# A change to a kernel

A Trainium2 kernel in Tile. Each change is traced through the code before it is run; then its result is given, and at the end why.

## The inputs

From the reference program:

~~~python
D_MODEL = 1024
BATCH = 1
SEQ = 512
DEPTH = 2
CHUNK = 64
HEAD_DIM = 64
QBLOCK = 128
ROPE_THETA = 10000.0
EPS = 1e-6
NEG = -1e30
A_HEADS = 8
IDX_HEADS = 4
IDX_DIM = 64
IDX_TOPK_MAX = 256
B_HEADS = 8
B_PAST_CHUNKS = 8
B_REL_CLIP = 256
C_HEADS = 8
D_HEADS = 8
D_KV_HEADS = 2
D_GROUP = D_HEADS // D_KV_HEADS
D_WINDOW = 128
D_WINDOW_CHUNKS = -(-D_WINDOW // CHUNK)
D_FF = 2816
CONV_WIDTH = 3
N_EVEN = (DEPTH + 1) // 2
N_ODD = DEPTH // 2
EVEN_SPLITS = (A_HEADS * HEAD_DIM, A_HEADS * HEAD_DIM, A_HEADS * HEAD_DIM,
               IDX_HEADS * IDX_DIM, IDX_DIM, IDX_HEADS,
               B_HEADS * HEAD_DIM, B_HEADS * HEAD_DIM, B_HEADS * HEAD_DIM)
ODD_SPLITS = (C_HEADS * HEAD_DIM, C_HEADS * HEAD_DIM, C_HEADS * HEAD_DIM, C_HEADS,
              D_HEADS * HEAD_DIM, D_KV_HEADS * HEAD_DIM, D_KV_HEADS * HEAD_DIM)
EVEN_IN = sum(EVEN_SPLITS)
ODD_IN = sum(ODD_SPLITS)
EVEN_OUT = (A_HEADS + B_HEADS) * HEAD_DIM
_drawn_inputs = setup_inputs
def setup_inputs(seed: int = 0) -> dict:
    key = jax.random.key(seed)
    ks = jax.random.split(key, 17)
    f32 = jnp.float32
    nrm = lambda k, shape, s: jax.random.normal(k, shape, f32) * s
    return {
        'x': nrm(ks[0], (BATCH, SEQ, D_MODEL), 1.0),
        'norm_mix_g': 1.0 + nrm(ks[1], (DEPTH, D_MODEL), 0.1),
        'norm_ffn_g': 1.0 + nrm(ks[2], (DEPTH, D_MODEL), 0.1),
        'norm_out_g': 1.0 + nrm(ks[3], (D_MODEL,), 0.1),
        'even_w_in': nrm(ks[4], (N_EVEN, D_MODEL, EVEN_IN), D_MODEL ** -0.5),
        'even_w_out': nrm(ks[5], (N_EVEN, EVEN_OUT, D_MODEL), EVEN_OUT ** -0.5),
        'idx_k_ln_g': 1.0 + nrm(ks[6], (N_EVEN, IDX_DIM), 0.1),
        'idx_k_ln_b': nrm(ks[7], (N_EVEN, IDX_DIM), 0.02),
        'rel_bias': nrm(ks[8], (N_EVEN, B_HEADS, 2 * B_REL_CLIP + 1), 0.5),
        'odd_w_in': nrm(ks[9], (N_ODD, D_MODEL, ODD_IN), D_MODEL ** -0.5),
        'odd_w_out': nrm(ks[10], (N_ODD, ODD_OUT, D_MODEL), ODD_OUT ** -0.5),
        'forget_b': jax.random.uniform(ks[11], (N_ODD, C_HEADS), f32, 1.0, 5.0),
        'sinks': nrm(ks[12], (N_ODD, D_HEADS), 1.0),
        'ffn_w_up': nrm(ks[13], (DEPTH, D_MODEL, 2 * D_FF), D_MODEL ** -0.5),
        'ffn_conv_w': nrm(ks[14], (DEPTH, CONV_WIDTH, 2 * D_FF), CONV_WIDTH ** -0.5),
        'ffn_conv_b': nrm(ks[15], (DEPTH, 2 * D_FF), 0.02),
        'ffn_w_down': nrm(ks[16], (DEPTH, D_FF, D_MODEL), D_FF ** -0.5),
    }
def setup_inputs(seed=0):
    import zlib
    import numpy as np
    out = dict(_drawn_inputs(seed))
    spreads = {}
    factors = {'idx_k_ln_b': 4.264, 'sinks': 8.0}
    for name, (base, spread) in spreads.items():
        noise = np.random.default_rng([zlib.crc32(name.encode()), seed]).standard_normal(out[name].shape)
        drawn = base * np.exp(spread * noise) if base else spread * noise
        out[name] = jnp.asarray(drawn.astype(out[name].dtype))
    for name, factor in factors.items():
        out[name] = (out[name] * factor).astype(out[name].dtype)
    return out
~~~

## The kernel

This version passes the check below. Parts that the changes do not touch are left out, as marked.

~~~python
from contextlib import ExitStack
import numpy as np
import concourse.bass as bass
import concourse.tile as tile
from concourse import mybir
from concourse.masks import make_identity
from concourse._compat import with_exitstack
F32 = mybir.dt.float32
F32R = mybir.dt.float32r
AF = mybir.ActivationFunctionType
OP = mybir.AluOpType
PSUM = bass.MemoryType.PSUM
D = 1024
SEQ = 512
NT = SEQ // 128
KD = D // 128
HD = 64
# ... lines 18 to 20 left out
BIG = 1e30
TOPK = 128
NC_FF = 2 * NFF
def stream_plan():
    plan = []
    for g in range(4):
        plan.append(("i", g))
    for g in range(4):
        plan.append(("vB", g))
    for p in range(4):
        plan.append(("qB", p))
        plan.append(("kB", p))
    for nm in ("A1", "vA", "A2"):
        for g in range(4):
            plan.append((nm, g))
    for half in ("oB", "oA"):
        for n in range(2):
            for g in range(2):
                plan.append((half, n, g))
    plan += ffn_plan(0)
    for g in range(4):
        plan.append(("d", g))
    for g in range(4):
        plan.append(("vC", g))
    for p in range(4):
        plan.append(("qC", p))
        plan.append(("kC", p))
    for g in range(4):
        plan.append(("qD", g))
    for half in ("oC", "oD"):
        for n in range(2):
            for g in range(2):
                plan.append((half, n, g))
    plan += ffn_plan(1)
    return plan
def ffn_plan(layer):
    plan = []
    for j in range(NFF):
        plan.append(("g", layer, j))
        plan.append(("u", layer, j))
    for n in range(2):
        for g in range(NFF // 2):
            plan.append(("w", layer, n, g))
    return plan
PLAN = stream_plan()
WIDE = [k for k in PLAN if k[0] not in ("i", "d")]
WIDE_AT = {k: i for i, k in enumerate(WIDE)}
NI = 324
ND = 264
@with_exitstack
def trunk(ctx, tc, a, out):
    nc = tc.nc
    cp = ctx.enter_context(tc.tile_pool(name="const", bufs=1))
    hp = ctx.enter_context(tc.tile_pool(name="resid", bufs=1))
    xp = ctx.enter_context(tc.tile_pool(name="xt", bufs=1))
    wp = ctx.enter_context(tc.tile_pool(name="wts", bufs=4))
    sp = ctx.enter_context(tc.tile_pool(name="scr", bufs=2))
    smp = ctx.enter_context(tc.tile_pool(name="small", bufs=8))
    acc = ctx.enter_context(tc.tile_pool(name="acc", bufs=4, space=PSUM))
    ps2 = ctx.enter_context(tc.tile_pool(name="ps2", bufs=2, space=PSUM))
    def bank(tag, shape=(128, 512)):
        pool = acc if tag == "acc" else ps2
        return pool.tile(list(shape), F32, name=tag, tag=tag)
    h = [hp.tile([128, D], F32, name=f"h{t}") for t in range(NT)]
    for t in range(NT):
        nc.sync.dma_start(h[t], a["x"][t * 128:(t + 1) * 128, :])
    ident = cp.tile([128, 128], F32, name="ident")
# ... lines 88 to 96 stand in the diff
            self.ready = {}
        def issue(self):
            key = PLAN[self.pos]
            self.pos += 1
            if key[0] == "i":
                src, w = a["w_i"][key[1]], 2 * NI
            elif key[0] == "d":
                src, w = a["w_d"][key[1]], 2 * ND
            else:
                src, w = a["w"][WIDE_AT[key]], 1024
            raw = wp.tile([128, 1024], F32, name="raw", tag="raw", bufs=2)
            nc.sync.dma_start(raw[:, :w], src)
            hi = wp.tile([128, 1024], F32R, name="whi", tag="whi")
# ... lines 110 to 112 left out
            self.ready[key] = (hi, lo)
        def ahead(self, n):
            while len(self.ready) < n and self.pos < len(PLAN):
                self.issue()
        def get(self, key, ncol):
            while key not in self.ready:
                self.issue()
            hi, lo = self.ready.pop(key)
# ... lines 121 to 126 stand in the diff
        nc.tensor.matmul(o, ll, rh, start=False, stop=stop)
    xT = [xp.tile([128, KD, SEQ], F32R, name=f"xT{i}") for i in range(2)]
    def hilo(dh, dl, src):
        nc.scalar.activation(dh, src, AF.Copy)
        nc.vector.tensor_tensor(dl, src, dh.bitcast(F32), OP.subtract)
    def load_gain(i):
        g = cp.tile([128, D], F32, name="gain", tag="gain")
        nc.sync.dma_start(g, a["gains"][i:i + 1, :].partition_broadcast(128))
        return g
    epsc = cp.tile([128, 1], F32, name="epsc")
    nc.vector.memset(epsc, EPS)
    def inv_root(dst, v):
        nc.scalar.activation(dst, v, AF.Sqrt, bias=epsc)
        nc.vector.reciprocal(dst, dst)
    def normed(t, g):
        xn = sp.tile([128, D], F32, name="scr", tag="scr")
        ms = smp.tile([128, 1], F32, name="ms", tag="s1")
        nc.scalar.activation(xn, h[t], AF.Square, scale=1.0 / 32.0, accum_out=ms)
        rs = smp.tile([128, 1], F32, name="rs", tag="s1")
# ... lines 146 to 165 stand in the diff
        def piece(t):
            if t == 0:
                hold["w"] = [W.get((name, g), ncol) for g in range(4)]
            tok_piece(hold["w"], t, ncol, evac)
        return [lambda t=t: piece(t) for t in range(NT)]
    def chan_tile(key):
        W.ahead(2)
        wh, wl = W.get(key, 128)
# ... lines 174 to 179 stand in the diff
        t1, t2 = tmp[:, 0, :nh], tmp[:, 1, :nh]
        c = ropeC[:, t, which, :]
        s = ropeS[:, t, which, :]
        if len(c.shape) == 2:
            c = c[:, None, :].to_broadcast([128, nh, HD])
            s = s[:, None, :].to_broadcast([128, nh, HD])
            nc.vector.tensor_tensor(t1, src, c, OP.mult)
            nc.vector.tensor_tensor(t2[:, :, 0:32], src[:, :, 32:64], s[:, :, 0:32], OP.mult)
            nc.vector.tensor_tensor(t2[:, :, 32:64], src[:, :, 0:32], s[:, :, 32:64], OP.mult)
        else:
            n2 = nh // 2
            c = c[:, :, None, :].to_broadcast([128, 2, n2, HD])
            s = s[:, :, None, :].to_broadcast([128, 2, n2, HD])
# ... lines 193 to 195 left out
            nc.vector.tensor_tensor(v1, sv, c, OP.mult)
            nc.vector.tensor_tensor(v2[:, :, :, 0:32], sv[:, :, :, 32:64], s[:, :, :, 0:32], OP.mult)
            nc.vector.tensor_tensor(v2[:, :, :, 32:64], sv[:, :, :, 0:32], s[:, :, :, 32:64], OP.mult)
        for d in (dst if isinstance(dst, list) else [dst]):
            nc.gpsimd.tensor_tensor(d, t1, t2, OP.add)
    def add_resid(t, n, o):
        hs = h[t][:, n * 512:(n + 1) * 512]
# ... lines 203 to 228 stand in the diff
        Ls = [P[:, 64 * i * (i + 1):64 * (i + 1) * (i + 2)] for i in range(NT)]
        for i in range(NT):
            w = 128 * (i + 1)
            s = bank("s")[:, :w]
            q0, q1 = [qk[r0:r0 + 64, b, 0, i * 128:w] for b in range(2)]
            k0, k1 = [qk[r0:r0 + 64, b, 1, 0:w] for b in range(2)]
            mm3(s, q0, q1, k0, k1, True, True)
            L = Ls[i]
            nc.vector.tensor_tensor_reduce(out=L, in0=s, in1=bias[i], scale=1.0, scalar=3e38,
                                           op0=OP.add, op1=OP.min, accum_out=nm[:, i:i + 1])
            nc.scalar.activation(L, L, AF.Exp, scale=-1.0, bias=nm[:, i:i + 1],
                                 accum_out=sm[:, i:i + 1])
        rs = smp.tile([128, NT], F32, name="rs4", tag="s4")
        nc.vector.reciprocal(rs, sm)
# ... lines 243 to 252 stand in the diff
                where[j] = off
                for i in range(j, NT):
                    nc.tensor.transpose(pt[:, off:off + 128], Ls[i][:, j * 128:(j + 1) * 128], ident)
                    off += 128
            th = mp.tile([128, 512], F32R, name="PTh", tag="PTh", bufs=3)
            tl = mp.tile([128, 512], F32R, name="PTl", tag="PTl", bufs=3)
# ... lines 259 to 271 stand in the diff
        Y = job["pair"]["Y"]
        r = slice(64 * e, 64 * e + 64)
        nc.scalar.activation(Y[r], o[64 * (1 - e):64 * (1 - e) + 64], AF.Copy)
        nc.vector.tensor_tensor(Y[r], o[r], Y[r], OP.add)
        if e == 1:
            y = job["pair"]["y"] = mp.tile([128, 2, 512], F32R, name="yT", tag="yT", bufs=5 if ybufs == 2 else 4)
            hilo(y[:, 0], y[:, 1], Y)
    def evac_v(VS, nh):
        def f(t, o):
            ov = o.rearrange("p (h d) -> p h d", h=nh)
            hilo(VS[:, t, :, 0, :], VS[:, t, :, 1, :], ov)
        return f
    def chan_pair(mp, qkey, kkey, store):
        def q():
            qk = mp.tile([128, 2, 2, SEQ], F32R, name="qk", tag="qk", bufs=3)
            store["qk"] = qk
            o = chan_tile(qkey)
            nc.scalar.activation(qk[:, 0, 0], o, AF.Copy, scale=-0.125)
            nc.vector.scalar_tensor_tensor(qk[:, 1, 0], o, -0.125, qk[:, 0, 0].bitcast(F32),
                                           op0=OP.mult, op1=OP.subtract)
        def k():
            qk = store["qk"]
            o = chan_tile(kkey)
            hilo(qk[:, 0, 1], qk[:, 1, 1], o)
        return [q, k]
    gain = load_gain(0)
    W.ahead(1)
# ... lines 299 to 309 stand in the diff
            raw = mp.tile([128, 5, HD], F32, name="ir", tag="Y", bufs=2)
            nc.scalar.activation(raw[:, 0:4].rearrange("p a d -> p (a d)"), o[:, 0:256], AF.Copy)
            nc.vector.tensor_copy(wi[:, t, :], o[:, 320:324])
            st6 = smp.tile([128, 6], F32, name="st6", tag="s6")
            mv = smp.tile([128, 2], F32, name="mv", tag="s2")
            nc.vector.bn_stats(st6, o[:, 256:320])
            nc.vector.bn_aggr(mv, st6)
            rstd = smp.tile([128, 1], F32, name="rstd", tag="s1")
            inv_root(rstd, mv[:, 1:2])
            kk = raw[:, 4]
# ... lines 320 to 336 stand in the diff
        work = {}
        def idx_scores(i):
            w = 128 * (i + 1)
            wk = mp.tile([128, w], F32, name=f"wk{i}", tag=f"wk{i}")
            work[i] = wk
            tmp = mp.tile([128, 2, 512], F32, name="P", tag="P", bufs=2)
            for hh in range(4):
                r0 = 64 * (hh % 2)
                s = bank("s")[:, :w]
                mm3(s, iq[r0:r0 + 64, 0, hh // 2, i * 128:w], iq[r0:r0 + 64, 1, hh // 2, i * 128:w],
                    ik[r0:r0 + 64, 0, 0, 0:w], ik[r0:r0 + 64, 1, 0, 0:w], True, True)
                rl = tmp[:, hh % 2, :w]
                nc.scalar.activation(rl, s, AF.Relu)
                if hh == 0:
                    nc.vector.tensor_scalar(wk, rl, wi[:, i, 0:1], 0.0, op0=OP.mult, op1=OP.add)
                else:
                    nc.vector.scalar_tensor_tensor(wk, rl, wi[:, i, hh:hh + 1], wk, op0=OP.mult, op1=OP.add)
            nc.gpsimd.memset(wk[0:64, w - 64:w], -BIG)
        def topk(i):
# ... lines 356 to 360 left out
            nc.vector.tensor_scalar(wk, wk, -2e38, BIG, op0=OP.is_gt, op1=OP.mult)
            nc.gpsimd.memset(wk[0:64, 128 * i + 64:128 * i + 128], BIG)
        def bias_b(hh):
            def f():
                T = mp.tile([128, 512], F32, name="T", tag="T", bufs=2)
                nc.gpsimd.dma_start(T, a["relb"][hh])
                nc.gpsimd.tensor_scalar(T, T, -1.0, 1.0, op0=OP.mult, op1=OP.mult)
                nc.gpsimd.memset(T[0:64, 448:512], BIG)
                return [T[:, 384 - 128 * i:512] for i in range(NT)]
            return f
        pairs = [{} for _ in range(8)]
        VA = {}
        qkA = {}
        def evac_vA(t, o):
            if t == 0:
                VA["t"] = mp.tile([128, NT, 8, 2, HD], F32R, name="VS", tag="VS", bufs=1)
            evac_v(VA["t"], 8)(t, o)
        def evac_A(half):
            def f(t, o):
# ... lines 380 to 395 stand in the diff
        for i in range(1, NT):
            idx_scores(i)
        fills = []
        for p in range(1, 4):
            fills += chan_pair(mp, ("qB", p), ("kB", p), pairs[p])
        fills += tok_group("A1", 512, evac_A(0))
        fill_b = [fills[n:n + 1] for n in range(6)] + [fills[6:8], fills[8:10]]
        fv = tok_group("vA", 512, evac_vA)
        f2 = tok_group("A2", 512, evac_A(1))
        fill_a = [fv, f2[:2], f2[2:3], f2[3:]]
        items = [("B", hh, fill_b[hh]) for hh in range(8)] + \
                [("A", hh, fill_a[hh] if hh < 4 else []) for hh in range(8)]
# ... lines 408 to 439 stand in the diff
            fp = st.enter_context(tc.tile_pool(name=f"ffn{layer}", bufs=1))
            cw = fp.tile([128, NC_FF, 4], F32, name="cw")
            nc.gpsimd.dma_start(cw, a["conv"][layer])
            act = [fp.tile([128, 2, SEQ], F32R, name=f"act{j}") for j in range(NFF)]
            def conv(o, c, dst):
                nc.scalar.activation(dst, o, AF.Identity, scale=cw[:, c, 2:3], bias=cw[:, c, 3:4])
                nc.vector.scalar_tensor_tensor(dst[:, 1:], o[:, :SEQ - 1], cw[:, c, 1:2], dst[:, 1:],
# ... lines 447 to 458 stand in the diff
            for n in range(2):
                os_ = [bank("acc") for t in range(NT)]
                tail = NFF // 2 - (3 if n == 1 else 0)
                for g in range(tail):
                    W.ahead(2)
                    wh, wl = W.get(("w", layer, n, g), 512)
                    for t in range(NT):
                        for k in range(2):
                            kk = 2 * g + k
                            mm3(os_[t], act[kk][:, 0, t * 128:(t + 1) * 128], act[kk][:, 1, t * 128:(t + 1) * 128],
                                wh[:, k, :], wl[:, k, :], kk == 0, kk == NFF - 1)
                rest = [W.get(("w", layer, n, g), 512) for g in range(tail, NFF // 2)]
                for t in range(NT):
                    for g in range(tail, NFF // 2):
                        wh, wl = rest[g - tail]
                        for k in range(2):
# ... lines 475 to 480 stand in the diff
    gain2 = {}
# ... lines 482 to 488 stand in the diff
        fb = cp.tile([128, 8], F32, name="fb")
        nc.gpsimd.dma_start(fb, a["forget_b"].partition_broadcast(128))
        nsink = cp.tile([128, 8], F32, name="nsink")
        sink = cp.tile([128, 8], F32, name="sink")
        nc.gpsimd.dma_start(sink, a["sinks"].partition_broadcast(128))
        nc.vector.tensor_scalar(nsink, sink, -1.0, None, op0=OP.mult)
        dmask = mp.tile([128, 256], F32, name="dmask")
        nc.vector.memset(dmask, 0.0)
        nc.vector.memset(dmask[0:64, 192:256], BIG)
        nc.vector.memset(dmask[64:128, 0:64], BIG)
        tri = mp.tile([128, SEQ], F32R, name="tri", tag="yT", bufs=4)
        trif = mp.tile([128, SEQ], F32, name="trif", tag="Y")
        nc.gpsimd.memset(trif, 1.0)
        nc.gpsimd.affine_select(out=trif, in_=trif, pattern=[[1, SEQ]], compare_op=OP.is_ge, fill=0.0,
                                base=0, channel_multiplier=-1)
        nc.vector.tensor_copy(tri, trif)
        kdT = mp.tile([128, 2, SEQ], F32R, name="kdT")
        VD = mp.tile([128, NT, 2, 2, HD], F32R, name="VD")
        zf = cp.tile([128, NT, 8], F32, name="zf")
# ... lines 508 to 518 stand in the diff
        lf = cp.tile([128, NT, 8], F32, name="lf")
        nc.vector.tensor_scalar(e1, zf, -1.0, None, op0=OP.mult)
        nc.vector.tensor_tensor(e1, e1, zf, OP.min)
        nc.scalar.activation(e1, e1, AF.Exp)
        nc.scalar.activation(e1, e1, AF.Ln, bias=1.0)
        nc.vector.tensor_scalar(lf, zf, 0.0, None, op0=OP.min)
        nc.vector.tensor_tensor(lf, lf, e1, OP.subtract)
        lfh = cp.tile([128, 2, NT, 8], F32R, name="lfh")
        nc.vector.tensor_copy(lfh[:, 0], lf)
        nc.vector.tensor_tensor(lfh[:, 1], lf, lfh[:, 0].bitcast(F32), OP.subtract)
# ... lines 529 to 534 stand in the diff
                nc.tensor.matmul(pf[:, j * 128:], lfh[:, b, j, :], tri[:, :512 - 128 * j],
                                 start=(j == 0 and b == 0), stop=(j == NT - 1 and b == 1))
        FT = mp.tile([8, SEQ], F32, name="FT", tag="Y")
        FTh = mp.tile([40, SEQ], F32R, name="FTh")
        nc.vector.memset(FTh.bitcast(F32), 0.0)
# ... lines 540 to 552 stand in the diff
            def f():
                sel = mp.tile([40, 128], F32R, name="sel", tag="sel", bufs=2)
                nc.vector.tensor_tensor(sel, ident[:40, hh:hh + 1].to_broadcast([40, 128]),
                                        ident[:40, 32 + hh:33 + hh].to_broadcast([40, 128]), OP.add)
                pb = bank("tp")
                nc.tensor.matmul(pb, sel, FTh, start=True, stop=True)
                gs = []
                Gt = mp.tile([128, 1280], F32, name="G", tag="G")
                for i in range(NT):
                    w = 128 * (i + 1)
                    G = Gt[:, 64 * i * (i + 1):64 * (i + 1) * (i + 2)]
                    nc.scalar.activation(G, pb[:, :w], AF.Identity, bias=nF[:, i, hh:hh + 1])
                    dg = G[:, i * 128:w]
                    nc.gpsimd.affine_select(out=dg, in_=dg, pattern=[[-1, 128]], compare_op=OP.is_ge,
                                            fill=BIG, base=0, channel_multiplier=1)
                    gs.append(G)
                return gs
            return f
        for f in chan_pair(mp, ("qC", 0), ("kC", 0), pairs[0]):
            f()
        fills = []
        for p in range(1, 4):
            fills += chan_pair(mp, ("qC", p), ("kC", p), pairs[p])
        qd = {}
        def evac_qd(t, o):
# ... lines 578 to 605 stand in the diff
            k0 = (i - 1) * 128 if i else 0
            r0 = 64 * g
            nm = smp.tile([128, 4], F32, name="nm", tag="s4")
            sm = smp.tile([128, 4], F32, name="sm", tag="s4")
            P = mp.tile([128, 4, 256], F32, name="P", tag="P", bufs=2)
            Ls = [P[:, 0:2], P[:, 2:4]]
            for hh in range(2):
                s = bank("s", (128, 2, 256))
                L = Ls[hh]
                for e in range(2):
                    j = 2 * hh + e
                    qt = qd[hh]
                    mm3(s[:, e, :nk], qt[r0:r0 + 64, 0, e, i * 128:(i + 1) * 128],
                        qt[r0:r0 + 64, 1, e, i * 128:(i + 1) * 128],
                        kdT[r0:r0 + 64, 0, k0:k0 + nk], kdT[r0:r0 + 64, 1, k0:k0 + nk], True, True)
                for e in range(2):
                    j = 2 * hh + e
# ... lines 623 to 625 left out
                    nc.scalar.activation(L[:, e, :nk], L[:, e, :nk], AF.Exp, scale=-1.0, bias=nm[:, j:j + 1],
                                         accum_out=sm[:, j:j + 1])
            es = smp.tile([128, 4], F32, name="es", tag="s4")
            nc.vector.tensor_tensor(es, nm, sink[:, 4 * g:4 * g + 4], OP.add)
            nc.scalar.activation(es, es, AF.Exp)
            nc.vector.tensor_tensor(sm, sm, es, OP.add)
            rs = smp.tile([128, 4], F32, name="rs4", tag="s4")
            nc.vector.reciprocal(rs, sm)
            for j in range(4):
# ... lines 635 to 643 stand in the diff
                    nc.tensor.transpose(pt[:, j, :], Ls[j // 2][:, j % 2, n * 128:(n + 1) * 128], ident)
# ... lines 645 to 650 stand in the diff
            r = slice(64 * g, 64 * g + 64)
            nc.scalar.activation(Yd[r], o[64 * (1 - g):64 * (1 - g) + 64], AF.Copy)
            nc.vector.tensor_tensor(Yd[r], o[r], Yd[r], OP.add)
# ... lines 654 to 663 stand in the diff
        pend = None
# ... lines 665 to 678 stand in the diff
            gain2["g"] = load_gain(4)
        xn = normed(t, gain2["g"])
        nc.sync.dma_start(out[t * 128:(t + 1) * 128, :], xn)
    ffn(1, after1)
def _layout(inp):
    f = {k: np.ascontiguousarray(v) for k, v in inp.items()}
    w0, w1 = f["even_w_in"][0], f["odd_w_in"][0]
    wo0, wo1 = f["even_w_out"][0], f["odd_w_out"][0]
    up, dn = f["ffn_w_up"], f["ffn_w_down"]
    qa, ka, va, qi, ki, wi, qb, kb, vb = [int(v) for v in np.cumsum([0, 512, 512, 512, 256, 64, 4, 512, 512])]
    qc, kc, vc, fc, qd, kd, vd = [int(v) for v in np.cumsum([0, 512, 512, 512, 8, 512, 128])]
# ... lines 690 to 692 left out
    def chan(w, c0):
        return w[:, c0:c0 + 128].reshape(KD, 128, 128).transpose(1, 0, 2).reshape(128, 1024)
    def r(c0, n):
        return np.arange(c0, c0 + n)
    dperm = np.concatenate([r(64 * (4 * g + j), 64) for j in range(4) for g in range(2)])
    wo1d = wo1[512:][dperm]
    def one(key):
        nm = key[0]
        if nm == "vB":
            return tok(w0, key[1], r(vb, 512))
        if nm == "qB":
            return chan(w0, qb + 128 * key[1])
        if nm == "kB":
            return chan(w0, kb + 128 * key[1])
        if nm == "vA":
            return tok(w0, key[1], r(va, 512))
        if nm in ("A1", "A2"):
            o = 0 if nm == "A1" else 256
            return tok(w0, key[1], np.concatenate([r(qa + o, 256), r(ka + o, 256)]))
        if nm == "oB":
            return tok(wo0[512:], key[2], r(512 * key[1], 512))
        if nm == "oA":
            return tok(wo0[:512], key[2], r(512 * key[1], 512))
        if nm == "vC":
            return tok(w1, key[1], r(vc, 512))
        if nm == "qC":
            return chan(w1, qc + 128 * key[1])
        if nm == "kC":
            return chan(w1, kc + 128 * key[1])
        if nm == "qD":
            return tok(w1, key[1], qd + dperm)
        if nm == "oC":
            return tok(wo1[:512], key[2], r(512 * key[1], 512))
        if nm == "oD":
            return tok(wo1d, key[2], r(512 * key[1], 512))
        if nm == "g":
            return chan(up[key[1]], 128 * key[2])
        if nm == "u":
            return chan(up[key[1]], DFF + 128 * key[2])
        if nm == "w":
            return tok(dn[key[1]], key[3], r(512 * key[2], 512))
        raise KeyError(key)
# ... lines 735 to 739 left out
    arr["w_i"] = np.stack([tok(w0, g, r(qi, NI)) for g in range(4)])
# ... lines 741 to 749 left out
    inv = (np.float32(1.0) / np.power(np.float32(10000.0), np.arange(0, HD, 2, dtype=np.float32) / np.float32(HD)))
# ... lines 751 to 755 left out
    for nm, tab in (("ropeC", C), ("ropeS", S)):
        both = np.stack([tab * sc, tab], axis=1)
        arr[nm] = both.reshape(NT, 128, 2, HD).transpose(1, 0, 2, 3)
    return {k: np.ascontiguousarray(v, dtype=np.float32) for k, v in arr.items()}
def kernel(**inputs):
# ... lines 761 to 765 left out
    aps = {k: nc.dram_tensor(f"in_{k}", v.shape, mybir.dt.from_np(v.dtype), kind="ExternalInput").ap()
           for k, v in data.items()}
    out = nc.dram_tensor("out_y", (SEQ, D), F32, kind="ExternalOutput").ap()
# ... lines 769 to 772 left out
~~~

## The check

Each version is built for the chip and then run in the instruction-level simulator with its race detector on. The run must end, and the outputs must be finite and agree with the reference within bounds. A version can fail by a data race, a semaphore race, a deadlock, NaN or inf, wrong values, a read of memory that it has not written, or a refusal by the build. The simulator fills memory that was never written with NaN and refuses most reads of bytes that still belong to an earlier tile. Tile gives a tile its slot at its first write; tiles of one tag take their slots in the order in which the code first writes them, while other ready work may be reordered; a deadlock over slots is found when the kernel is built.

## Change 1, to the kernel above

~~~diff
--- before.py
+++ after.py
@@ -88,9 +88,6 @@
     make_identity(nc, ident)
     ropeC = cp.tile([128, NT, 2, HD], F32, name="ropeC")
     ropeS = cp.tile([128, NT, 2, HD], F32, name="ropeS")
-    cmask = cp.tile([128, 128], F32, name="cmask")
-    nc.vector.memset(cmask, 0.0)
-    nc.vector.memset(cmask[0:64, 64:128], BIG)
     class Stream:
         def __init__(self):
             self.pos = 0
@@ -121,6 +118,22 @@
             k = 1024 // ncol if ncol in (128, 512) else 2
             return [x[:, :k * ncol].rearrange("p (k c) -> p k c", k=k) for x in (hi, lo)]
     W = Stream()
+    class Later:
+        def __init__(self):
+            self.q = []
+        def push(self, n, fn):
+            self.q.append([n, fn])
+        def tick(self):
+            for e in self.q:
+                e[0] -= 1
+            due = [e for e in self.q if e[0] <= 0]
+            self.q = [e for e in self.q if e[0] > 0]
+            for e in due:
+                e[1]()
+        def drain(self):
+            while self.q:
+                self.q.pop(0)[1]()
+    later = Later()
     def mm3(o, lh, ll, rh, rl, start, stop):
         nc.tensor.matmul(o, lh, rh, start=start, stop=False)
         nc.tensor.matmul(o, lh, rl, start=False, stop=False)
@@ -146,20 +159,23 @@
         inv_root(rs, ms)
         nc.vector.scalar_tensor_tensor(xn, h[t], rs, g, op0=OP.mult, op1=OP.mult)
         return xn
-    def norm_tile(t, g):
+    def norm_tile(t, g, lag):
         xn = normed(t, g)
-        for q in range(2):
-            pt = bank("tp", (128, 4, 128))
-            for k in range(4):
-                nc.tensor.transpose(pt[:, k, :], xn[:, (4 * q + k) * 128:(4 * q + k + 1) * 128], ident)
-            hilo(xT[0][:, 4 * q:4 * q + 4, t * 128:(t + 1) * 128],
-                 xT[1][:, 4 * q:4 * q + 4, t * 128:(t + 1) * 128], pt)
+        def turn():
+            for q in range(2):
+                pt = bank("tp", (128, 4, 128))
+                for k in range(4):
+                    nc.tensor.transpose(pt[:, k, :], xn[:, (4 * q + k) * 128:(4 * q + k + 1) * 128], ident)
+                hilo(xT[0][:, 4 * q:4 * q + 4, t * 128:(t + 1) * 128],
+                     xT[1][:, 4 * q:4 * q + 4, t * 128:(t + 1) * 128], pt)
+        later.push(lag, turn)
     def tok_piece(ws, t, ncol, evac):
         o = bank("acc")
         for k in range(KD):
             wh, wl = ws[k // 2]
             mm3(o[:, :ncol], xT[0][:, k, t * 128:(t + 1) * 128], xT[1][:, k, t * 128:(t + 1) * 128],
                 wh[:, k % 2, :], wl[:, k % 2, :], k == 0, k == KD - 1)
+        later.tick()
         evac(t, o[:, :ncol])
     def tok_group(name, ncol, evac):
         hold = {}
@@ -174,6 +190,7 @@
         o = bank("acc")
         for k in range(KD):
             mm3(o, wh[:, k, :], wl[:, k, :], xT[0][:, k, :], xT[1][:, k, :], k == 0, k == KD - 1)
+        later.tick()
         return o
     def rope(src, t, which, dst, nh):
         tmp = sp.tile([128, 2, 8, HD], F32, name="scr", tag="scr")
@@ -203,26 +220,25 @@
         nc.vector.tensor_tensor(hs, o, hs, OP.add)
     def out_half(name, ys, after=None):
         hold = {}
-        def piece(t):
-            if t == 0:
-                hold["w"] = {(n, g): W.get((name, n, g), 512) for n in range(2) for g in range(2)}
-            for n in range(2):
-                o = bank("acc")
-                for k in range(4):
-                    wh, wl = hold["w"][(n, k // 2)]
-                    y = ys[k]
-                    mm3(o, y[:, 0, t * 128:(t + 1) * 128], y[:, 1, t * 128:(t + 1) * 128],
-                        wh[:, k % 2, :], wl[:, k % 2, :], k == 0, k == 3)
-                add_resid(t, n, o)
-            if after is not None:
+        def piece(t, n):
+            if t == 0 and n == 0:
+                hold["w"] = {(m, g): W.get((name, m, g), 512) for m in range(2) for g in range(2)}
+            o = bank("acc")
+            for k in range(4):
+                wh, wl = hold["w"][(n, k // 2)]
+                y = ys[k]
+                mm3(o, y[:, 0, t * 128:(t + 1) * 128], y[:, 1, t * 128:(t + 1) * 128],
+                    wh[:, k % 2, :], wl[:, k % 2, :], k == 0, k == 3)
+            later.tick()
+            add_resid(t, n, o)
+            if after is not None and n == 1:
                 after(t)
-        return [lambda t=t: piece(t) for t in range(NT)]
+        return [lambda t=t, n=n: piece(t, n) for t in range(NT) for n in range(2)]
     def load_rope():
         nc.sync.dma_start(ropeC, a["ropeC"])
         nc.sync.dma_start(ropeS, a["ropeS"])
     def a_scores(mp, job):
         qk, r0, bias = job["qk"], job["r0"], job["bias"]
-        bias = bias() if callable(bias) else bias
         nm = smp.tile([128, NT], F32, name="nm", tag="s4")
         sm = smp.tile([128, NT], F32, name="sm", tag="s4")
         P = mp.tile([128, 1280], F32, name="P", tag="P", bufs=2)
@@ -243,10 +259,9 @@
         for i in range(NT):
             nc.gpsimd.tensor_scalar(Ls[i], Ls[i], rs[:, i:i + 1], 1.0, op0=OP.mult, op1=OP.mult)
         return Ls
-    def a_finish(mp, job, Ls, ybufs=2):
-        packs = [[0], [1, 3], [2]]
+    def a_finish(mp, job, Ls, fills, ybufs=2):
         where = {}
-        for pk in packs:
+        def turn(pk):
             pt = bank("tp")
             off = 0
             for j in pk:
@@ -259,13 +274,19 @@
             hilo(th[:, :off], tl[:, :off], pt[:, :off])
             for j in pk:
                 where[j] = (th, tl, where[j])
+        turn([0])
+        turn([1, 3])
+        for f in fills:
+            f()
+        turn([2])
         o = bank("acc")
-        for j in range(NT):
+        order = [0, 1, 3, 2]
+        for j in order:
             th, tl, off = where[j]
             n = 512 - 128 * j
             v = job["V"][:, j].rearrange("p a d -> p (a d)")
             nc.tensor.matmul(o[:, j * 128:512], v, th[:, off:off + n], start=j == 0, stop=False)
-            nc.tensor.matmul(o[:, j * 128:512], v, tl[:, off:off + n], start=False, stop=j == NT - 1)
+            nc.tensor.matmul(o[:, j * 128:512], v, tl[:, off:off + n], start=False, stop=j == order[-1])
         e = job["e"]
         if e == 0:
             job["pair"]["Y"] = mp.tile([128, 512], F32, name="Y", tag="Y", bufs=ybufs)
@@ -299,11 +320,12 @@
     load_rope()
     with ExitStack() as st:
         mp = st.enter_context(tc.tile_pool(name="mix0", bufs=1))
-        lng = cp.tile([128, 2, HD], F32, name="lng")
+        cmask = mp.tile([128, 128], F32, name="cmask")
+        nc.vector.memset(cmask, 0.0)
+        nc.vector.memset(cmask[0:64, 64:128], BIG)
+        lng = mp.tile([128, 2, HD], F32, name="lng")
         nc.sync.dma_start(lng, a["idx_ln"].partition_broadcast(128))
         wi = cp.tile([128, NT, 4], F32, name="wi")
-        for t in range(NT):
-            norm_tile(t, gain)
         iq = mp.tile([128, 2, 2, SEQ], F32R, name="qk", tag="qk", bufs=3)
         ik = mp.tile([128, 2, 2, SEQ], F32R, name="qk", tag="qk", bufs=3)
         def evac_idx(t, o):
@@ -320,17 +342,24 @@
             nc.vector.tensor_scalar(kk, o[:, 256:320], mv[:, 0:1], rstd, op0=OP.subtract, op1=OP.mult)
             nc.vector.tensor_tensor(kk, kk, lng[:, 0], OP.mult)
             nc.vector.tensor_tensor(kk, kk, lng[:, 1], OP.add)
-            qr = sp.tile([128, 6, HD], F32, name="scr2", tag="scr2", bufs=1)
+            qr = sp.tile([128, 6, HD], F32, name="scr2", tag="scr2", bufs=2)
             rope(raw, t, 1, qr[:, 0:5], 5)
             nc.gpsimd.tensor_copy(qr[:, 5], qr[:, 4])
-            pt = bank("tp", (128, 4, 128))
-            for b in range(3):
-                nc.tensor.transpose(pt[:, b, :], qr[:, 2 * b:2 * b + 2].rearrange("p a d -> p (a d)"), ident)
-            ts_ = slice(t * 128, (t + 1) * 128)
-            hilo(iq[:, 0, :, ts_], iq[:, 1, :, ts_], pt[:, 0:2])
-            hilo(ik[:, 0, 0, ts_], ik[:, 1, 0, ts_], pt[:, 2])
-        for f in tok_group("i", NI, evac_idx):
-            f()
+            def turn():
+                pt = bank("tp", (128, 4, 128))
+                for b in range(3):
+                    nc.tensor.transpose(pt[:, b, :], qr[:, 2 * b:2 * b + 2].rearrange("p a d -> p (a d)"), ident)
+                ts_ = slice(t * 128, (t + 1) * 128)
+                hilo(iq[:, 0, :, ts_], iq[:, 1, :, ts_], pt[:, 0:2])
+                hilo(ik[:, 0, 0, ts_], ik[:, 1, 0, ts_], pt[:, 2])
+            later.push(2, turn)
+        norm_tile(0, gain, 0)
+        later.tick()
+        fi = tok_group("i", NI, evac_idx)
+        for t in range(NT):
+            if t < NT - 1:
+                norm_tile(t + 1, gain, 1)
+            fi[t]()
         VB = mp.tile([128, NT, 8, 2, HD], F32R, name="VS", tag="VS", bufs=1)
         for f in tok_group("vB", 512, evac_v(VB, 8)):
             f()
@@ -380,16 +409,18 @@
                 if t == 0:
                     for p in range(2):
                         qkA[2 * half + p] = mp.tile([128, 2, 2, SEQ], F32R, name="qk", tag="qk", bufs=3)
-                qr = sp.tile([128, 8, HD], F32, name="scr2", tag="scr2", bufs=1)
+                qr = sp.tile([128, 8, HD], F32, name="scr2", tag="scr2", bufs=2)
                 rope(o.rearrange("p (a d) -> p a d", a=8), t, slice(0, 2), qr, 8)
-                pt = bank("tp", (128, 2, 2, 128))
-                for b in range(4):
-                    nc.tensor.transpose(pt[:, b // 2, b % 2, :],
-                                        qr[:, 2 * b:2 * b + 2].rearrange("p a d -> p (a d)"), ident)
-                for p in range(2):
-                    qk = qkA[2 * half + p]
-                    ts_ = slice(t * 128, (t + 1) * 128)
-                    hilo(qk[:, 0, :, ts_], qk[:, 1, :, ts_], pt[:, :, p, :])
+                def turn():
+                    pt = bank("tp", (128, 2, 2, 128))
+                    for b in range(4):
+                        nc.tensor.transpose(pt[:, b // 2, b % 2, :],
+                                            qr[:, 2 * b:2 * b + 2].rearrange("p a d -> p (a d)"), ident)
+                    for p in range(2):
+                        qk = qkA[2 * half + p]
+                        ts_ = slice(t * 128, (t + 1) * 128)
+                        hilo(qk[:, 0, :, ts_], qk[:, 1, :, ts_], pt[:, :, p, :])
+                later.push(1, turn)
             return f
         for f in chan_pair(mp, ("qB", 0), ("kB", 0), pairs[0]):
             f()
@@ -408,32 +439,38 @@
         def finish_pair_list(lo_):
             return [pairs[lo_ + p]["y"] for p in range(4)]
         pend = None
+        nb = {0: bias_b(0)()}
         for kind, hh, fs in items:
             p = hh // 2
             if kind == "B":
                 job = dict(qk=pairs[p]["qk"], r0=64 * (hh % 2), e=hh % 2, pair=pairs[p],
-                           V=VB[:, :, hh], bias=bias_b(hh))
+                           V=VB[:, :, hh], bias=nb.pop(hh))
+                if hh < 7:
+                    nb[hh + 1] = bias_b(hh + 1)()
             else:
                 if hh == 0:
+                    later.drain()
                     for i in (1, 2, 3):
                         topk(i)
                 if hh == 4:
+                    later.drain()
                     oB = out_half("oB", finish_pair_list(0))
                 if hh >= 4:
-                    fs = [oB[hh - 4]]
+                    fs = oB[2 * (hh - 4):2 * (hh - 4) + 2]
                 job = dict(qk=qkA[p], r0=64 * (hh % 2), e=hh % 2, pair=pairs[4 + p],
                            bias=[cmask, work[1], work[2], work[3]])
             Ls = a_scores(mp, job)
             if pend is not None:
-                a_finish(mp, *pend)
-            for f in fs:
-                f()
+                a_finish(mp, *pend, fs)
+            else:
+                for f in fs:
+                    f()
             if kind == "A":
                 job["V"] = VA["t"][:, :, hh]
             pend = (job, Ls)
-        a_finish(mp, *pend)
+        a_finish(mp, *pend, [])
         gain = load_gain(1)
-        for f in out_half("oA", finish_pair_list(4), after=lambda t: norm_tile(t, gain)):
+        for f in out_half("oA", finish_pair_list(4), after=lambda t: norm_tile(t, gain, 2)):
             f()
     def ffn(layer, after):
         with ExitStack() as st:
@@ -447,12 +484,30 @@
                                                op0=OP.mult, op1=OP.add)
                 nc.vector.scalar_tensor_tensor(dst[:, 2:], o[:, :SEQ - 2], cw[:, c, 0:1], dst[:, 2:],
                                                op0=OP.mult, op1=OP.add)
+            def part(ws, o, c0, c1):
+                wh, wl = ws
+                for k in range(KD):
+                    mm3(o[:, c0:c1], wh[:, k, :], wl[:, k, :], xT[0][:, k, c0:c1], xT[1][:, k, c0:c1],
+                        k == 0, k == KD - 1)
+            early = {}
+            for key in (("g", layer, 0), ("u", layer, 0), ("g", layer, 1)):
+                ws = W.get(key, 128)
+                o = bank("acc")
+                part(ws, o, 0, 256)
+                early[key] = (ws, o)
+            later.drain()
+            def up(key):
+                if key in early:
+                    ws, o = early.pop(key)
+                    part(ws, o, 256, 512)
+                    return o
+                return chan_tile(key)
             for j in range(NFF):
                 tmp = sp.tile([128, 2, SEQ], F32, name="scr", tag="scr")
-                g = chan_tile(("g", layer, j))
+                g = up(("g", layer, j))
                 conv(g, j, tmp[:, 0])
                 nc.scalar.activation(tmp[:, 0], tmp[:, 0], AF.Silu)
-                u = chan_tile(("u", layer, j))
+                u = up(("u", layer, j))
                 conv(u, NFF + j, tmp[:, 1])
                 nc.vector.tensor_tensor(tmp[:, 0], tmp[:, 0], tmp[:, 1], OP.mult)
                 hilo(act[j][:, 0], act[j][:, 1], tmp[:, 0])
@@ -475,6 +530,7 @@
                             kk = 2 * g + k
                             mm3(os_[t], act[kk][:, 0, t * 128:(t + 1) * 128], act[kk][:, 1, t * 128:(t + 1) * 128],
                                 wh[:, k, :], wl[:, k, :], kk == 0, kk == NFF - 1)
+                    later.tick()
                     add_resid(t, n, os_[t])
                     if n == 1:
                         after(t)
@@ -482,7 +538,7 @@
     def after0(t):
         if t == 0:
             gain2["g"] = load_gain(2)
-        norm_tile(t, gain2["g"])
+        norm_tile(t, gain2["g"], 1 if t < 3 else 2)
     ffn(0, after0)
     with ExitStack() as st:
         mp = st.enter_context(tc.tile_pool(name="mix1", bufs=1))
@@ -508,11 +564,13 @@
         def evac_d(t, o):
             hilo(VD[:, t, :, 0, :], VD[:, t, :, 1, :], o[:, 128:256].rearrange("p (a d) -> p a d", a=2))
             nc.vector.tensor_tensor(zf[:, t, :], o[:, 256:264], fb, OP.add)
-            qr = sp.tile([128, 2, HD], F32, name="scr2", tag="scr2", bufs=1)
+            qr = sp.tile([128, 2, HD], F32, name="scr2", tag="scr2", bufs=2)
             rope(o[:, 0:128].rearrange("p (a d) -> p a d", a=2), t, 1, qr, 2)
-            pt = bank("tp", (128, 128))
-            nc.tensor.transpose(pt, qr.rearrange("p a d -> p (a d)"), ident)
-            hilo(kdT[:, 0, t * 128:(t + 1) * 128], kdT[:, 1, t * 128:(t + 1) * 128], pt)
+            def turn():
+                pt = bank("tp", (128, 128))
+                nc.tensor.transpose(pt, qr.rearrange("p a d -> p (a d)"), ident)
+                hilo(kdT[:, 0, t * 128:(t + 1) * 128], kdT[:, 1, t * 128:(t + 1) * 128], pt)
+            later.push(2, turn)
         for f in tok_group("d", ND, evac_d):
             f()
         e1 = cp.tile([128, NT, 8], F32, name="e1")
@@ -529,6 +587,7 @@
         VC = mp.tile([128, NT, 8, 2, HD], F32R, name="VS", tag="VS", bufs=1)
         vC = tok_group("vC", 512, evac_v(VC, 8))
         vC[0]()
+        vC[1]()
         pf = bank("acc")[:8, :]
         for j in range(NT):
             for b in range(2):
@@ -540,13 +599,12 @@
         nc.vector.tensor_copy(FT, pf)
         nc.vector.tensor_copy(FTh[0:8], FT)
         nc.vector.tensor_tensor(FTh[32:40], FT, FTh[0:8].bitcast(F32), OP.subtract)
-        vC[1]()
+        vC[2]()
         nF = cp.tile([128, NT, 8], F32, name="nF")
         pt = bank("tp", (128, NT, 8))
         for t in range(NT):
             nc.tensor.transpose(pt[:, t, :], FT[:, t * 128:(t + 1) * 128], ident[:8, :8])
         nc.vector.tensor_scalar(nF, pt, -1.0, None, op0=OP.mult)
-        vC[2]()
         vC[3]()
         pairs = [{} for _ in range(4)]
         def bias_c(hh):
@@ -578,28 +636,35 @@
             if t == 0:
                 for g in range(2):
                     qd[g] = mp.tile([128, 2, 2, SEQ], F32R, name="qk", tag="qk", bufs=3)
-            qr = sp.tile([128, 8, HD], F32, name="scr2", tag="scr2", bufs=1)
+            qr = sp.tile([128, 8, HD], F32, name="scr2", tag="scr2", bufs=2)
             rope(o.rearrange("p (a d) -> p a d", a=8), t, 0, qr, 8)
-            pt = bank("tp", (128, 4, 128))
-            for b in range(4):
-                nc.tensor.transpose(pt[:, b, :], qr[:, 2 * b:2 * b + 2].rearrange("p a d -> p (a d)"), ident)
-            ts_ = slice(t * 128, (t + 1) * 128)
-            for g in range(2):
-                hilo(qd[g][:, 0, :, ts_], qd[g][:, 1, :, ts_], pt[:, 2 * g:2 * g + 2, :])
+            def turn():
+                pt = bank("tp", (128, 4, 128))
+                for b in range(4):
+                    nc.tensor.transpose(pt[:, b, :], qr[:, 2 * b:2 * b + 2].rearrange("p a d -> p (a d)"), ident)
+                ts_ = slice(t * 128, (t + 1) * 128)
+                for g in range(2):
+                    hilo(qd[g][:, 0, :, ts_], qd[g][:, 1, :, ts_], pt[:, 2 * g:2 * g + 2, :])
+            later.push(1, turn)
         fills += tok_group("qD", 512, evac_qd)
         fill_c = [fills[n:n + 1] for n in range(6)] + [fills[6:8], fills[8:10]]
         pend = None
+        nb = {0: bias_c(0)()}
         for hh in range(8):
             p = hh // 2
             job = dict(qk=pairs[p]["qk"], r0=64 * (hh % 2), e=hh % 2, pair=pairs[p],
-                       V=VC[:, :, hh], bias=bias_c(hh))
+                       V=VC[:, :, hh], bias=nb.pop(hh))
             Ls = a_scores(mp, job)
+            if hh < 7:
+                nb[hh + 1] = bias_c(hh + 1)()
             if pend is not None:
-                a_finish(mp, *pend, ybufs=1)
-            for f in fill_c[hh]:
-                f()
+                a_finish(mp, *pend, fill_c[hh], ybufs=1)
+            else:
+                for f in fill_c[hh]:
+                    f()
             pend = (job, Ls)
-        a_finish(mp, *pend, ybufs=1)
+        a_finish(mp, *pend, [], ybufs=1)
+        later.drain()
         oC = out_half("oC", [pairs[p]["y"] for p in range(4)])
         def d_scores(i, g):
             nk = 256 if i else 128
@@ -635,9 +700,9 @@
                 l = Ls[j // 2][:, j % 2, :nk]
                 nc.gpsimd.tensor_scalar(l, l, rs[:, j:j + 1], 1.0, op0=OP.mult, op1=OP.mult)
             return Ls
-        def d_finish(i, g, Ls, Yd):
+        def d_finish(i, g, Ls, Yd, fills):
             blocks = [i - 1, i] if i else [0]
-            o = bank("acc", (128, 4, 128))
+            pts = []
             for n, b in enumerate(blocks):
                 pt = bank("tp", (128, 4, 128))
                 for j in range(4):
@@ -645,6 +710,12 @@
                 th = mp.tile([128, 4, 128], F32R, name="PTh", tag="PTh", bufs=3)
                 tl = mp.tile([128, 4, 128], F32R, name="PTl", tag="PTl", bufs=3)
                 hilo(th, tl, pt)
+                pts.append((th, tl))
+            for f in fills:
+                f()
+            o = bank("acc", (128, 4, 128))
+            for n, b in enumerate(blocks):
+                th, tl = pts[n]
                 v = VD[:, b, g].rearrange("p a d -> p (a d)")
                 nc.tensor.matmul(o, v, th, start=n == 0, stop=False)
                 nc.tensor.matmul(o, v, tl, start=False, stop=n == len(blocks) - 1)
@@ -654,10 +725,10 @@
         ydt = mp.tile([128, 4, 2, SEQ], F32R, name="VS", tag="VS", bufs=1)
         yd = [ydt[:, j] for j in range(4)]
         Yds = {}
-        def d_end(i, g, Ls):
+        def d_end(i, g, Ls, fills):
             if g == 0:
                 Yds[i] = mp.tile([128, 4, 128], F32, name="Y", tag="Y")
-            d_finish(i, g, Ls, Yds[i])
+            d_finish(i, g, Ls, Yds[i], fills)
             if g == 1:
                 for j in range(4):
                     hilo(yd[j][:, 0, i * 128:(i + 1) * 128], yd[j][:, 1, i * 128:(i + 1) * 128], Yds[i][:, j])
@@ -665,14 +736,14 @@
         units = [(i, g) for i in range(NT) for g in range(2)]
         for n, (i, g) in enumerate(units):
             Ls = d_scores(i, g)
-            if n < 4:
+            if pend is not None:
+                d_end(*pend, [oC[n]])
+            else:
                 oC[n]()
-            if pend is not None:
-                d_end(*pend)
             pend = (i, g, Ls)
-        d_end(*pend)
+        d_end(*pend, [])
         gain = load_gain(3)
-        for f in out_half("oD", yd, after=lambda t: norm_tile(t, gain)):
+        for f in out_half("oD", yd, after=lambda t: norm_tile(t, gain, 2)):
             f()
     def after1(t):
         if t == 0:
~~~

### Trace

1. Hunks in order.
   - `cmask` (512 B) and `lng` (512 B) move from `const` to the `mix0` pool.
   - A `Later` queue is added; `tick` runs in `tok_piece`, `chan_tile`, `out_half` and the FFN down projection.
   - `norm_tile` defers its transposes, so `xn` (tag `scr`, 2 slots) lives longer and tag `tp` is used later.
   - `out_half` yields eight pieces instead of four.
   - `a_scores` takes a bias already built, and `nb` builds it ahead (tags `T`, `sel`, `G`, `tp`).
   - `a_finish` runs `fills` between `turn([1, 3])` and `turn([2])`, and its accumulation order is 0, 1, 3, 2.
   - `evac_idx`, `evac_A`, `evac_d` and `evac_qd` defer transposes; `scr2` goes to 2 slots.
   - FFN gains `early` half tiles in three `acc` banks, and `after0` a lag.
   - `vC` pieces are shifted.
   - `d_finish` runs fills before its `acc` tile, and the oC pieces move there.

2. `Later` mechanics. `tick` decrements every entry, replaces `self.q`, then runs those due in push order. No `turn` pushes, so nothing is lost.

3. Index group by hand. `norm_tile(0, gain, 0)` then `tick` writes `xT` columns 0..127. At t=0, xn1 takes the second `scr` slot; `fi[0]` reads block 0, and its tick emits the turn for block 1. `evac_idx` then needs a third `scr` tile, and xn0's readers are already emitted. At t=2 the tick emits index turn 0 and norm turn 3; qr2 then reuses qr0's slot. Index turns 2 and 3 are emitted in `vB` pieces 0 and 1, ahead of `idx_scores(1)`. Every `iq` and `ik` column therefore has a writer before its read.

4. Does the new PV order break PSUM accumulation? j=0 covers columns 0..511 with `start=j == 0`; j=1, 3, 2 add on 128.., 384.. and 256... The bits are set by j=0, and `stop` has no numeric effect by the Trainium skill's PSUM page. The sum is the same set of terms.

5. Prefetched biases. `T` has 2 slots: T(hh+1) is written while T(hh) is live, and T(hh-1) was read by an emitted `a_scores`. `G` has one slot, but `bias_c(hh + 1)()` follows `a_scores(mp, job)` for hh, so the last reader precedes the new writer. `a_scores` uses tag `s`, not `tp`, so the bank `pb` holds nothing up in a circle.

6. `qk` slots with the moved fills. Order: iq, ik, B0, B1, B2, B3, A0, A1, A2, A3 over 3 slots. A0 and A1 replace B1 and B2, whose scores (items up to 5) precede item 6. A3 replaces A0; its first write comes in a turn ticked by the second `A2` piece at item 1, after `a_scores` of heads 0 and 1. The drains at hh == 0 and hh == 4 place the last turns before the reads. No cycle arises on this tag.

7. `VS` tag, `bufs=1`. `VB` is one tile, read by `v = job["V"][:, j]` in `a_finish` for B heads 0..7. `VA["t"]` uses the same tag and is first written by `evac_v(VA["t"], 8)(t, o)` at t=0. Where does that now fall relative to the last read of `VB`? The pieces are `fv`, and `fill_a = [fv, f2[:2], f2[2:3], f2[3:]]` hands all four to item ("A", 0). At that item `pend` is the B head 7 job with `V=VB[:, :, 7]`. The call is `a_finish(mp, *pend, fs)`, which does `turn([0])`, `turn([1, 3])`, then `for f in fills: f()`, then `turn([2])`, then `o = bank("acc")` and the PV matmuls that read `VB`. Before the change, the whole of `a_finish` for B7 came before the four pieces.

8. Could out-of-order scheduling still let the PV matmuls of B7 go first? They need an `acc` bank. `acc = ... bufs=4`, and tiles of one tag are first written in code order:
   - vA piece 0 → one bank, piece 1 → second, piece 2 → third, piece 3 → fourth (earlier banks drain freely).
   - B7's `o` → the fifth, so it needs piece 0's bank back.
   - Piece 0's bank is released only after `hilo(VS[:, t, :, 0, :], VS[:, t, :, 1, :], ov)` reads it, and that writes the `VA` tile.
   - The `VA` tile needs the single `VS` slot, held by `VB` until all its readers finish.
   - `VB`'s last readers are B7's PV matmuls into `o`.

   The circle is o → bank of piece 0 → `VA` slot → `VB` release → o. All four banks belong to pieces that evacuate into `VA`, so no other release breaks it. Nothing here depends on timing.

9. Does the same shape recur in mix1? `VC` is read through C head 7, finished by `a_finish(mp, *pend, [], ybufs=1)` before `ydt` is first written in `d_end`. Fills there write `qk`, not `VS`. No cycle on that tag.

10. FFN `early`: three `acc` banks are held with columns 0..255 done, then `later.drain()` uses only `tp`. Lag 2 from `norm_tile(3)` leaves at most the last block pending, so columns 0..255 of `xT` are already written. `part(ws, o, 256, 512)` sets `start` again at k=0 and clears bits for the bank, but columns 0..255 are complete and their data stays. Four weight slots hold three live keys. This place closes.

11. Space in mix1, the tightest pool, in bytes per partition. Residual 16384, xT 32768, weights 40960, `scr` 8192 and `scr2` 4096 give 102400. Constants come to about 9664 and small tiles to 1024. The mix1 tags give 24576 (qk) + 16384 (VS) + 2048 (Y) + 16384 (yT) + 1024 (dmask) + 4096 (kdT) + 4096 (VD) + 2048 (FTh) + 1024 (sel) + 5120 (G) + 10240 (P) + 12288 (PT) = 99328. The total is 212416 against about 212,800. It is close, and the omitted top-k lines may add a small tag, but the printed lines stay below the limit.

12. Weighing. The `VS`/`acc` circle at item ("A", 0) is certain on every schedule and is met when slots are assigned. The space total is tight but shows no overflow. The forecast is that the build will find a slot deadlock between the four `vA` pieces and the final PV product of B head 7.

Verdict before the run: it deadlocks (chance of passing: 4 in 100).

### Result

The version deadlocked.

~~~text
DeadlockException: Deadlock detected!
Tile gain_5421 (needed by I-5422, InstDMACopy from kernel.py::147) is waiting for a slot of tag 'gain' (without tag= or offset=, a tile's tag is its name) of pool 'const' (bufs=1); all of that tag's slots are held by gain_2874.
Tile VS_1912 (needed by I-1913, InstActivation from kernel.py::143) is waiting for a slot of tag 'VS' (without tag= or offset=, a tile's tag is its name) of pool 'mix0' (bufs=1); all of that tag's slots are held by VS_417.
Tile acc_2003 (needed by I-2004, InstMatmult from kernel.py::288) is waiting for a slot of tag 'acc' (without tag= or offset=, a tile's tag is its name) of pool 'acc' (bufs=4); all of that tag's slots are held by acc_1887, acc_1915, acc_1942, acc_1969.
Tile s_2199 (needed by I-2200, InstMatmult from kernel.py::138) is waiting for a slot of tag 's' (without tag= or offset=, a tile's tag is its name) of pool 'ps2' (bufs=2); all of that tag's slots are held by s_2187, s_2193.
Tile PTh_2055 (needed by I-2057, InstActivation from kernel.py::143) is waiting for a slot of tag 'PTh' (without tag= or offset=, a tile's tag is its name) of pool 'mix0' (bufs=3); all of that tag's slots are held by PTh_1850, PTh_1859, PTh_1999.
Tile P_2186 (needed by I-2191, InstCustomDveAnt from kernel.py::253) is waiting for a slot of tag 'P' (without tag= or offset=, a tile's tag is its name) of pool 'mix0' (bufs=2); all of that tag's slots are held by P_1814, P_2019.
Tile whi_2468 (needed by I-2470, InstActivation from kernel.py::108) is waiting for a slot of tag 'whi' (without tag= or offset=, a tile's tag is its name) of pool 'wts' (bufs=4); all of that tag's slots are held by whi_2070, whi_2076, whi_2082, whi_2088.
Tile raw_2478 (needed by I-2479, InstDMACopy from kernel.py::105) is waiting for a slot of tag 'raw' (without tag= or offset=, a tile's tag is its name) of pool 'wts' (bufs=2); all of that tag's slots are held by raw_2466, raw_2472.
[cut]
~~~

## Trying a fix

Steps 7 and 8 found it: `VS_1912` is the `VA` tile waiting for `VS_417`, which is `VB`; `acc_2003` is B head 7's `o`, behind the `vA` banks `acc_1887`, `acc_1915`, `acc_1942`, `acc_1969`. Only item ("A", 0) needs its fills after `a_finish`.

~~~diff
--- before.py
+++ after.py
@@ -461,7 +461,8 @@
                            bias=[cmask, work[1], work[2], work[3]])
             Ls = a_scores(mp, job)
+            swap = kind == "A" and hh == 0
             if pend is not None:
-                a_finish(mp, *pend, fs)
-            else:
+                a_finish(mp, *pend, [] if swap else fs)
+            if pend is None or swap:
                 for f in fs:
                     f()
~~~

B head 7's PV product now takes its `acc` bank and finishes reading `VB` before any `vA` piece writes `VA`, so the circle is open. Every other item keeps its interleaved fills. No tile or byte is added. The remaining risk is a fault that this deadlock hid: the split FFN accumulation of step 10. It shows no error by count, so a pass is likely. Chance of passing: 85 in 100.

The patched version passed the check.

The run confirms that the order at item ("A", 0) was the fault and that no second one lay behind it; the patched version was not run on a chip. The patch cures the fault. At item ("A", 0) alone it puts the four `vA` pieces back after the finish of B head 7. Splitting the FFN halves passed with the rest and was not tested alone. The printed lines show no other place to mend.

## Why change 1 failed

The deciding rule, given with the check, is that tiles of one tag are first written in code order, so `o` cannot overtake the pieces in the queue for `acc` banks. Before the change these lines were protected by their order: `a_finish(mp, *pend)` came first, and `for f in fs:` after it, so `VB` had been read before the first piece wrote `VA["t"]`.

On a chip. The build stops while the instructions are being ordered, so no program exists and nothing reaches a chip.

The trace in hindsight. The trace's forecast of a deadlock was right. Step 8, built on step 7, decided it, and both hold.

Recounted, step 11's sums hold: 102400 + 9664 + 1024 + 99328 = 212416 bytes. That step rested partly on left-out lines. The patched version keeps the lines behind its space doubt, and those for the `qk` slots, the FFN halves and the accumulation order, and it passed the check with all of them.

To carry over. When filler work is moved inside a routine ahead of its last read of a tile, check whether the fillers first-write a tile that must take that tile's slot, and whether, until that write is done, they also hold every slot of a tag that the routine still needs for that read.
